# A change to a kernel

A Trainium2 kernel in raw Bass. Each change is traced through the code before it is run; then its result is given, and at the end why.

## The inputs

From the reference program:

~~~python
D_MODEL = 2048
BATCH = 1
SEQ = 256
DEPTH = 1
DN_HEADS = 16
DN_DK = 128
DN_DV = 128
DN_CONV = 4
DN_CHUNK = 64
DN_QK = DN_HEADS * DN_DK
DN_V = DN_HEADS * DN_DV
DA_HEADS = 16
DA_HEAD_DIM = 64
DA_V_DIM = 2 * DA_HEAD_DIM
DA_QK = DA_HEADS * 2 * DA_HEAD_DIM
DA_V = DA_HEADS * DA_V_DIM
Q_BLOCK = 128
D_FF = -(-8 * D_MODEL // (3 * 256)) * 256
DEEPNORM_ALPHA = (2 * DEPTH) ** 0.25
DEEPNORM_BETA = (8 * DEPTH) ** -0.25
LN_EPS = 1e-5
RMS_EPS = 1e-6
IN_SIZES = (DN_QK, DN_QK, DN_V, DN_V, DN_HEADS, DN_HEADS, DA_QK, DA_QK, DA_V, D_MODEL, D_MODEL)
D_IN = sum(IN_SIZES)
kernel_name = 'hybrid_gdn_diffattn_alibi_deepnorm'
_drawn_inputs = setup_inputs
def setup_inputs(seed: int = 0) -> dict:
    key = jax.random.key(seed)
    ks = jax.random.split(key, 16)
    f32 = jnp.float32
    bounds = _partition_bounds()
    def dense(k, shape, fan_in, gain=1.0):
        return jax.random.normal(k, shape, f32) * (gain * fan_in ** -0.5)
    col_scale = np.ones((D_IN,), np.float32)
    col_scale[bounds[2]:bounds[3]] = DEEPNORM_BETA
    col_scale[bounds[8]:bounds[9]] = DEEPNORM_BETA
    x = jax.random.normal(ks[0], (BATCH, SEQ, D_MODEL), f32)
    w_in = dense(ks[1], (DEPTH, D_MODEL, D_IN), D_MODEL) * jnp.asarray(col_scale)
    conv_w = dense(ks[2], (DEPTH, DN_CONV, 2 * DN_QK + DN_V), DN_CONV)
    a_log = jnp.log(jax.random.uniform(ks[3], (DEPTH, DN_HEADS), f32, 1.0, 16.0))
    dt = jnp.exp(jax.random.uniform(ks[4], (DEPTH, DN_HEADS), f32, math.log(1e-3), math.log(1e-1)))
    dt_bias = dt + jnp.log(-jnp.expm1(-dt))
    dn_norm_w = 1.0 + 0.02 * jax.random.normal(ks[5], (DEPTH, DN_DV), f32)
    da_lambda = 0.1 * jax.random.normal(ks[6], (DEPTH, 4, DA_HEAD_DIM), f32)
    da_norm_w = 1.0 + 0.02 * jax.random.normal(ks[7], (DEPTH, DA_V_DIM), f32)
    w_branch_a = dense(ks[8], (DEPTH, DN_V, D_MODEL), DN_V, DEEPNORM_BETA)
    w_branch_b = dense(ks[9], (DEPTH, DA_V, D_MODEL), DA_V, DEEPNORM_BETA)
    w_out = dense(ks[10], (DEPTH, D_MODEL, D_MODEL), D_MODEL, DEEPNORM_BETA)
    ln_g = 1.0 + 0.02 * jax.random.normal(ks[11], (DEPTH, 2, D_MODEL), f32)
    ln_b = 0.02 * jax.random.normal(ks[12], (DEPTH, 2, D_MODEL), f32)
    w_gate = dense(ks[13], (DEPTH, D_MODEL, D_FF), D_MODEL, DEEPNORM_BETA)
    w_up = dense(ks[14], (DEPTH, D_MODEL, D_FF), D_MODEL, DEEPNORM_BETA)
    w_down = dense(ks[15], (DEPTH, D_FF, D_MODEL), D_FF, DEEPNORM_BETA)
    return {'x': x, 'w_in': w_in, 'conv_w': conv_w, 'a_log': a_log, 'dt_bias': dt_bias,
            'dn_norm_w': dn_norm_w, 'da_lambda': da_lambda, 'da_norm_w': da_norm_w,
            'w_branch_a': w_branch_a, 'w_branch_b': w_branch_b, 'w_out': w_out,
            'ln_g': ln_g, 'ln_b': ln_b, 'w_gate': w_gate, 'w_up': w_up, 'w_down': w_down}
def setup_inputs(seed=0):
    import zlib
    import numpy as np
    out = dict(_drawn_inputs(seed))
    spreads = {}
    factors = {'a_log': 3.048, 'dn_norm_w': 8.0, 'da_lambda': 3.354, 'da_norm_w': 8.0}
    for name, (base, spread) in spreads.items():
        noise = np.random.default_rng([zlib.crc32(name.encode()), seed]).standard_normal(out[name].shape)
        drawn = base * np.exp(spread * noise) if base else spread * noise
        out[name] = __import__('jax').numpy.asarray(drawn.astype(out[name].dtype))
    for name, factor in factors.items():
        out[name] = (out[name] * factor).astype(out[name].dtype)
    return out
~~~

## The kernel

This version passes the check below. Parts that the changes do not touch are left out, as marked.

~~~python
import math
from contextlib import ExitStack
import numpy as np
import concourse.bass as bass
from concourse import mybir
F32 = mybir.dt.float32
I32 = mybir.dt.int32
F32R = mybir.dt.float32r
ALU = mybir.AluOpType
ACT = mybir.ActivationFunctionType
X = mybir.AxisListType.X
P = 128
D = 2048
SEQ = 256
TOK = SEQ // P
KC = D // P
HEADS = 16
HB = 4
NB = HEADS // HB
CH = 64
SB = 32
CONV = 4
D_FF = -(-8 * D // (3 * 256)) * 256
NG = 512
TK = 2
CONV_SLOTS = [(8, 10), (16, 18), (24, 26)]
DA_TURN = [(21, 23), (27, 29)]
DA_TURN_FIRST = [(10, 12), (18, 20)]
# ... lines 29 to 34 stand in the diff
ROUNDS = 5
TPG = KC // TK
RING = 4
AHEAD = 3
ALPHA = 2.0 ** 0.25
# ... lines 40 to 44 left out
BODY = 4 * TPG
N_DN, N_DA = 0, NB * BODY
N_GB = N_DA + NB * BODY
N_BR = N_GB + BODY
N_OUT = N_BR + 2 * BODY
N_FFN = N_OUT + BODY
N_TILES = N_FFN + 2 * TPG * FG + 4 * (D_FF // P // TK)
# ... lines 52 to 54 left out
for _n, _w in [("ident", P), ("after", P), ("same", P), ("upto", CH), ("eye", CH), ("incl", CH),
# ... lines 56 to 65 left out
SC = {"beta": (0, 8), "g": (8, 16), "eg": (16, 24), "tail": (24, 32)}
# ... lines 67 to 69 left out
def build(nc, xT, xrow, weights, w_ab, consts, early, params, lam_in, ln_in, out):
    ctx = ExitStack()
    def sb(name, shape, dt=F32):
        return ctx.enter_context(nc.sbuf_tensor(name, shape, dt))
    def sem(name):
        return ctx.enter_context(nc.semaphore(name))
    with ctx:
        act_x = sb("act_x", [P, 2, KC, SEQ], F32R)
        act_a = sb("act_a", [P, 2, KC, SEQ], F32R)
# ... lines 79 to 88 left out
        Tc = tmp("Tc", [P, 8, SB])
        TTc = tmp("TTc", [P, 8, SB])
        Pc = tmp("Pc", [P, 8, SB])
        masks = tmp("masks", [P, 7, SB])
# ... lines 93 to 99 left out
        act_b = sb("act_b", [P, 2, KC, SEQ], F32R)
        gates = sb("gates", [P, 2, TOK, D])
        y = gates[:, 0]
        lnp = gates[:, 1]
        raw = sb("raw", [P, RING, TK, NG])
        whi = sb("whi", [P, RING, TK, NG], F32R)
        wlo = sb("wlo", [P, RING, TK, NG], F32R)
        cst = sb("cst", [P, NCONST])
        par = sb("par", [P, NPARAM])
        scal = sb("scal", [P, NB, NSC])
        cur = sb("cur", [P, NSC])
        cw = sb("cw", [P, 3, HB, CONV])
        sm = sb("sm", [P, 72])
        dsm = sb("dsm", [P, NDS])
        half = sb("half", [P, 8])
        lam = sb("lam", [P, 2])
        g_all = sb("g_all", [P, TOK * HEADS])
        pz = sb("pz", [P, 4, TOK * HEADS])
        lnst = sb("lnst", [P, TOK, 4, 6])
        lnmv = sb("lnmv", [P, TOK, 2])
        hraw = sb("hraw", [P, TOK, NG])
# ... lines 121 to 128 stand in the diff
        def c(name):
            a, b = CONST[name]
            return cst[:, a:b]
        def s_(name):
# ... lines 133 to 137 left out
        C8 = [b[:, 0:8 * SB].rearrange("p (h d) -> p h d", h=8) for b in B]
# ... lines 139 to 152 left out
        w_ab2 = act_a[:, 0, 0:4, :].rearrange("p a b -> p (a b)").rearrange("p (k c) -> p k c", c=4 * HEADS)
# ... lines 154 to 160 left out
        def stay(i):
            return [flat(act_b[:, f, 4 * i:4 * i + 4, :]).rearrange("p (k n) -> p k n", k=TK) for f in range(2)]
# ... lines 163 to 187 left out
        once = """pe_passed pe_ab pe_abT act_ab2 dve_ab2 act_abT dve_two pe_sc0 act_pro dve_pro dve_sc0 act_tot dve_lam act_lam
            dve_x1 pe_x1T act_x1T dve_x1T pe_y act_var act_sig act_xn pro_chain ln_chain""".split()
        counted = """pe_conv dve_conv act_silu dve_cw act_tap
            dve_rows pe_dt act_decay pe_ktok act_sqk dve_ktail pe_kk dve_at dve_t act_tt pe_p dve_p pe_t
            pe_p21 act_p21 pe_x21 act_x21 pe_v dve_v pe_kq dve_qk
# ... lines 193 to 199 stand in the diff
                self.eng, self.sem, self.base, self.n = eng, sm_, base, 0
            def __call__(self, ins):
                self.n += 1
                ins.then_inc(self.sem, 1)
                self.eng.wait_ge(self.sem, self.base + self.n)
        def hi(buf, k, n, t0=0, t1=SEQ):
            return buf[:, 0, bass.ds(k, n), t0:t1]
        def lo(buf, k, n, t0=0, t1=SEQ):
            return buf[:, 1, bass.ds(k, n), t0:t1]
        def ffn_walk(eng, up, down):
            n, g, cnt = N_FFN, 4 * NB + 2 + NB + 2, NB
            up(n, g, cnt, None)
            with eng.Fori(1, 4) as f:
                up(n + 2 * TPG * f, g + f, cnt + f, (act_x, 4 * (f - 1)))
            up(n + 2 * TPG * 4, g + 4, cnt + 4, (act_x, 12))
            n, g, cnt = n + 2 * TPG * 5, g + 5, cnt + 5
            down(0, n, g, TPG, act_x, cnt, (act_b, 0))
            n, g = n + 4 * TPG, g + 2
            up(n, g, cnt, None)
            with eng.Fori(1, 3) as f:
                up(n + 2 * TPG * f, g + f, cnt + f, (act_b, 4 * f))
            up(n + 2 * TPG * 3, g + 3, cnt + 3, (act_b, 12))
            n, g, cnt = n + 2 * TPG * 4, g + 4, cnt + 4
            down(1, n, g, TPG, act_b, cnt, (act_x, 0))
            n, g = n + 4 * TPG, g + 2
            up(n, g, cnt, None)
            up(n + 2 * TPG, g + 1, cnt + 1, (act_x, 4))
            n, g, cnt = n + 4 * TPG, g + 2, cnt + 2
            down(2, n, g, 2 * (FG - 8), act_x, cnt, (act_x, 8))
        block = ctx.enter_context(nc.Block())
        @block.sync
        def _(sp):
# ... lines 232 to 261 left out
            sp.wait_ge(N["dve_oT2"], 1 + HEADS)
            for g in range(2):
                sp.dma_start(xres[g], xrow[g]).then_inc(xres_full[g], 16)
            for i in range(6):
                later(out_m + i)
                if i == 1:
                    sp.wait_ge(N["dve_m"], 1 + NB)
# ... lines 269 to 275 left out
            at = out_m + 6
# ... lines 277 to 287 left out
        def _(pe):
# ... lines 289 to 320 left out
            def prologue(s):
# ... lines 322 to 341 left out
                if s == 8:
                    pe.wait_ge(N["dve_pro"], 1)
                    mm(B[2][:, 0:32], c("same"), g_all[:, :])
                    mm(B[2][:, 32:64], c("after"), g_all[:, :]).then_inc(N["pe_sc0"], 1)
# ... lines 346 to 500 left out
            def da_turn(j, which, half, e, first):
# ... lines 502 to 504 left out
                pe.wait_ge(N["dve_oT2"], 1 + HB * j - (1 if which == 0 and not first else 0))
                for i in range(2):
                    for t in range(TOK):
                        h = 2 * half + i
                        last = nc.tensor.transpose(B[0][:, i * SEQ + t * P:i * SEQ + (t + 1) * P],
                                                   hraw[:, t, h * P:(h + 1) * P], ident)
                last.then_inc(N["pe_qkT"], 1)
            def da_mix(j, s, turning):
                for h, s0 in enumerate(HEAD_SLOTS):
# ... lines 514 to 523 left out
                    if s == s0 + 4:
# ... lines 525 to 527 left out
                        for i in range(3):
                            last = nc.tensor.transpose(B[3][:, i * P:(i + 1) * P], pr[:, 0, i * P:(i + 1) * P], ident)
                        last.then_inc(N["pe_pT"], 1)
                    if s == s0 + 5:
                        pe.wait_ge(N["act_pT"], 1 + HB * j + h + 1)
                        mm(B[3][:, 0:P], pT[:, 0:P], vda[:, 0, h * P:(h + 1) * P])
                        mm(B[3][:, P:2 * P], pT[:, P:2 * P], vda[:, 0, h * P:(h + 1) * P], True, False)
                        mm(B[3][:, P:2 * P], pT[:, 2 * P:3 * P], vda[:, 1, h * P:(h + 1) * P], False, True
                           ).then_inc(N["pe_pv"], 1)
                    if s == s0 + 7:
                        if h == HB - 1 and turning:
                            pe.wait_ge(N["act_qkT"], 1 + 4 * (j + 1) + 2)
                        pe.wait_ge(N["dve_oh2"], 1 + HB * j + h + 1)
                        pe.wait_ge(N["dve_oT2"], 1 + HB * j + h)
                        pe.wait_ge(N["dve_oT"], 1 + 2 * NB)
# ... lines 543 to 549 stand in the diff
                    for i in range(4):
                        last = nc.tensor.transpose(B4[t][:, i, :], hraw[:, t, i * P:(i + 1) * P], ident)
                last.then_inc(N["pe_mT"], 1)
            def body(n, g, a, mixes=(), before=None):
                for i in range(4):
# ... lines 555 to 566 left out
            body(0, 0, act_x, [prologue, lambda s: dn_conv(0, s), lambda s: dn_build(0, s)], x_ready)
            with pe.Fori(1, NB) as j:
                body(j * BODY, 2 * j, act_x, [lambda s: dn_scan(j - 1, s), lambda s: dn_conv(j, s),
# ... lines 570 to 575 left out
            body(N_DA, 2 * NB, act_x, [lambda s: dn_scan(NB - 1, s, True), lambda s: da_turns(0, s, True)])
            with pe.Fori(1, NB) as j:
                body(N_DA + j * BODY, 2 * NB + 2 * j, act_x,
                     [lambda s: da_mix(j - 1, s, True), lambda s: da_turns(j, s, False)])
            body(N_GB, 4 * NB, act_x, [lambda s: da_mix(NB - 1, s, False)])
            def first_up(n, g):
                pe.wait_ge(evac[0], g)
                for t in range(TOK):
                    for f in range(TPG):
                        if f % 2 == 0:
                            pe.wait_ge(N["dve_x1T"], 4 * t + f // 2 + 1)
                        end = half_tile(n + f, ffn_at(f), act_a, TK * f, 0, t, f == 0, f == TPG - 1)
                        if t == 0 and f == 1:
                            turn_x1(0, 3)
                        if t == 0 and f >= 4:
# ... lines 591 to 610 stand in the diff
            def turn_x1(t, cq):
                i = 4 * t + cq
                pe.wait_ge(N["dve_x1"], i + 1)
                if i >= 4:
# ... lines 615 to 619 left out
            for i in range(4):
                pe.wait_ge(evac[i % 2], g0 + NB + i // 2)
                if i < 3:
                    for q in range(TPG):
                        s = i * TPG + q
# ... lines 625 to 631 stand in the diff
                        end = half_tile(m + q, out_at(q), act_x, TK * q, 1, 0, q == 0, q == TPG - 1)
                    end.then_inc(N["pe_y"], 1)
                    for o in range(TPG):
                        q = (o + RING) % TPG
                        half_tile(m + q, out_at(q), act_x, TK * q, 1, 1, o == 0, o == TPG - 1).then_inc(tile_used, 1)
# ... lines 637 to 644 stand in the diff
                    pe.wait_ge(evac[i % 2], g + i // 2)
                    if piece == 2 and i == 3:
                        for t in range(TOK):
                            for q in range(tiles):
                                s = 3 * tiles + q
                                end = half_tile(n + s, end_at(s), buf, TK * q, 1, t, q == 0, q == tiles - 1)
                                if t == 1:
                                    end.then_inc(tile_used, 1)
                                elif q == tiles - 1:
                                    end.then_inc(N["pe_y"], 1)
                        continue
                    for q in range(tiles):
# ... lines 657 to 664 stand in the diff
            def copy(o, i, scale=1.0):
                return nc.scalar.activation(o, i, ACT.Copy, scale=scale)
            def split(n, s):
                if isinstance(n, int) and n + s + AHEAD >= N_TILES:
                    return
                rounds, r = divmod(s + AHEAD, RING)
                act.wait_ge(raw_full[r], (16 // RING) * n + 16 * (rounds + 1))
                act.wait_ge(tile_used, n + s)
                copy(whi[:, r], raw[:, r]).then_inc(hi_done, 1)
            def split_to(m, used, at):
                act.wait_ge(raw_full[m % RING], 16 * (m // RING + 1))
                act.wait_ge(tile_used, used)
                copy(at[0], raw[:, m % RING]).then_inc(hi_done, 1)
            def x_in(i):
                a, b = XP[i]
                act.wait_ge(xt_full[i], 16)
                copy(act_x[:, 0, a:b, :], xt(a, b)).then_inc(x_hi, 1)
            def w_in(i):
                if i < HALVED:
                    act.wait_ge(half_full[i], 16)
                    copy(whi[:, i, 0], raw[:, i, 0]).then_inc(first_hi, 1)
                    act.wait_ge(raw_full[i], 16)
                    copy(whi[:, i, 1], raw[:, i, 1]).then_inc(hi_done, 1)
                else:
                    act.wait_ge(raw_full[i], 16)
                    copy(whi[:, i], raw[:, i]).then_inc(hi_done, 1)
# ... lines 691 to 696 left out
            copy(w_ab2[:, :, 0:2 * HEADS], w_first).then_inc(N["act_ab2"], 1)
            def prologue(s):
                if s == 4:
                    act.wait_ge(N["pe_ab"], 1)
                    copy(oh[0:4 * HEADS, :, :], B[0][0:4 * HEADS, 0:SEQ].rearrange("p (t d) -> p t d", t=TOK)
# ... lines 702 to 753 left out
            def dn_build(j, s):
# ... lines 755 to 775 left out
                if s == 27:
                    act.wait_ge(N["pe_p21"], 1 + j + 1)
                    copy(Pm[CH:P], B8[1][CH:P]).then_inc(N["act_p21"], 1)
                if s == 28:
                    act.wait_ge(N["pe_x21"], 1 + j + 1)
                    copy(TTf[0:CH, :, CH:P], B8[2][0:CH], -1.0).then_inc(N["act_x21"], 1)
            def dn_scan(j, s, alone=False):
                if s == 1:
                    act.wait_ge(N["pe_so"], 1 + 2 * j + 1)
                    copy(S[:, :, :], B4[2]).then_inc(N["act_s"], 1)
                    act.wait_ge(N["pe_so"], 1 + 2 * j + 2)
                    copy(od[:, 0], B4[3]).then_inc(N["act_o0"], 1)
# ... lines 788 to 794 left out
                if s - 1 in OT_SLOTS:
                    t = OT_SLOTS.index(s - 1)
                    act.wait_ge(N["pe_oT"], 1 + 2 * j + t + 1)
                    copy(hi(act_a, HB * j, HB, t * P, (t + 1) * P), B4[2 + t if alone else 0]).then_inc(N["act_oT"], 1)
# ... lines 799 to 834 left out
            def da_mix(j, s):
                for h, s0 in enumerate(HEAD_SLOTS):
                    if s == s0 + 1:
                        act.wait_ge(N["dve_mx"], 1 + HB * j + h + 1)
                        for r, (a, b) in enumerate([(0, P), (P, 3 * P)]):
                            for m in range(2):
                                i = 2 * r + m
                                last = nc.scalar.activation(pr[:, m, a:b], pr[:, m, a:b], ACT.Exp,
                                                            bias=sm[:, 28 + i:29 + i], accum_out=sm[:, 32 + i:33 + i])
                        last.then_inc(N["act_exp"], 1)
                for h, s0 in enumerate(HEAD_SLOTS):
                    if s == s0 + 4:
                        act.wait_ge(N["pe_pT"], 1 + HB * j + h + 1)
                        act.wait_ge(N["pe_pv"], 1 + HB * j + h)
                        copy(pT[:, :], B[3][:, 0:3 * P]).then_inc(N["act_pT"], 1)
                    if s == s0 + 5:
                        act.wait_ge(N["pe_pv"], 1 + HB * j + h + 1)
                        for t in range(TOK):
                            last = nc.scalar.activation(pr[:, 1, t * P:(t + 1) * P], B[3][:, t * P:(t + 1) * P],
                                                        ACT.Square, accum_out=sm[:, 40 + t:41 + t])
                        last.then_inc(N["act_oss"], 1)
                    if s == s0 + 7:
                        act.wait_ge(N["pe_oT2"], 1 + HB * j + h + 1)
                        copy(hi(act_b, HB * j + h, 1), B[0][:, 0:SEQ].unsqueeze(1)).then_inc(N["act_oT2"], 1)
# ... lines 859 to 866 left out
            def gates_late(s):
                if 24 <= s < 30:
                    a, i = divmod(s - 24, 4)
                    if s == 24:
                        act.wait_ge(evac[0], 4 * NB + 2)
                        act.wait_ge(evac[1], 4 * NB + 1)
# ... lines 873 to 891 stand in the diff
                nc.scalar.activation(yv, yv, ACT.Identity, bias=sm[:, 60 + t:61 + t], scale=sm[:, 58 + t:59 + t]
                                     ).then_inc(N["act_xn"], 1)
            def split_x1(t, cq):
                i = 4 * t + cq
                act.wait_ge(N["pe_x1T"], i + 1)
                copy(act_a[:, 0, 4 * cq:4 * cq + 4, t * P:(t + 1) * P], B4[i % 4]).then_inc(N["act_x1T"], 1)
            def split_ffn(f):
                split_to(N_FFN + f, N_FFN + f - TPG + 1, ffn_at(f))
# ... lines 900 to 906 stand in the diff
            split_ffn(1)
            for cq in range(4):
                normalize(0, 0, cq)
            for f in range(2, 6):
# ... lines 911 to 920 left out
            for f in range(8, 12):
                split_ffn(f)
            def up(n, g, cnt, place):
                first = isinstance(n, int) and n == N_FFN
# ... lines 925 to 932 stand in the diff
                        for t in range(TOK):
                            last = nc.scalar.activation(vda[:, t, :], pg[0][t][:, :], ACT.Silu)
                        last.then_inc(evac[0], 1)
            def down(piece, n, g, tiles, buf, cnt, place):
                for s in range(4 * tiles):
                    if piece < 2:
# ... lines 939 to 946 stand in the diff
                    normalize(1, t, cq)
        @block.gpsimd
        def _(pool):
            G = nc.gpsimd
            ch = Chain(pool, N["pool_chain"], 1)
# ... lines 952 to 961 left out
            for j in range(NB + 1):
                if j > 0:
                    pool.wait_ge(N["dve_qs"], 1 + j)
                    root(d_("rs"), d_("qs")).then_inc(N["pool_rs"], 1)
                if j < NB:
                    pool.wait_ge(N["dve_ss"], 1 + j + 1)
                    ch(root(d_("rk"), d_("ss")))
                    G.tensor_tensor(d_("rinv"), d_("rk"), d_("ss"), ALU.mult).then_inc(N["pool_rinv"], 1)
        @block.vector
        def _(dve):
            V = nc.vector
            def tt(o, a, b, op):
                return V.tensor_tensor(o, a, b, op)
            def ts(o, a, s1, op0, s2=None, op1=None):
                if op1 is None:
                    return V.tensor_scalar(o, a, s1, None, op0)
                return V.tensor_scalar(o, a, s1, s2, op0, op1)
            def stt(o, a, s, b, op0, op1):
                return V.scalar_tensor_tensor(out=o, in0=a, scalar=s, in1=b, op0=op0, op1=op1)
# ... lines 981 to 989 left out
            def split(n, s):
                if isinstance(n, int) and n + s + AHEAD >= N_TILES:
                    return
                r = (s + AHEAD) % RING
                dve.wait_ge(hi_done, n + s + AHEAD + 1)
                dve.wait_ge(tile_used, n + s)
                tt(wlo[:, r], raw[:, r], whi[:, r], ALU.subtract).then_inc(lo_done, 1)
            def split_to(m, used, at):
                dve.wait_ge(hi_done, m + 1)
                dve.wait_ge(tile_used, used)
                tt(at[1], raw[:, m % RING], at[0], ALU.subtract).then_inc(lo_done, 1)
            pro = Chain(dve, N["pro_chain"])
            V.memset(warm, 0.0).then_inc(zeros, 1)
            V.memset(T[:, :, :], 0.0)
            def x_in(i):
                a, b = XP[i]
                dve.wait_ge(x_hi, i + 1)
                tt(act_x[:, 1, a:b, :], xt(a, b), act_x[:, 0, a:b, :], ALU.subtract).then_inc(x_lo, 1)
            def w_in(i):
                if i < HALVED:
                    dve.wait_ge(first_hi, i + 1)
                    tt(wlo[:, i, 0], raw[:, i, 0], whi[:, i, 0], ALU.subtract).then_inc(first_lo, 1)
                    dve.wait_ge(hi_done, i + 1)
                    tt(wlo[:, i, 1], raw[:, i, 1], whi[:, i, 1], ALU.subtract).then_inc(lo_done, 1)
                else:
                    dve.wait_ge(hi_done, i + 1)
                    tt(wlo[:, i], raw[:, i], whi[:, i], ALU.subtract).then_inc(lo_done, 1)
# ... lines 1017 to 1024 left out
            def prologue(s):
# ... lines 1026 to 1049 left out
                if s == 6:
# ... lines 1051 to 1062 left out
                    for t in range(TOK):
                        a = slice(t * HEADS, (t + 1) * HEADS)
                        pro(stt(g_all[:, a], e[:, a], -1.0, pz[:, 3, 0:HEADS], ALU.mult, ALU.mult))
                        g0 = SC["g"][0] + 4 * t
                        pro(V.tensor_copy(scal[:, :, g0:g0 + 4], g_all[:, a].rearrange("p (j h) -> p j h", h=HB)))
                    dve.wait_ge(N["act_lam"], 3)
                    ts(lam[:, 0:1], lam[:, 0:1], lam[:, 1:2], ALU.subtract, LAMBDA_INIT, ALU.add).then_inc(N["dve_pro"], 1)
                if s == 9:
                    dve.wait_ge(N["act_tot"], 1)
            def dn_conv(j, s):
# ... lines 1073 to 1078 left out
                for kind, slots in enumerate(CONV_SLOTS):
# ... lines 1080 to 1084 left out
                    for back in range(1, CONV):
                        for i in range(2):
# ... lines 1087 to 1089 left out
                            ins = stt(dst, B[0][:, i * SEQ:(i + 1) * SEQ - back], w, dst, ALU.mult, ALU.add)
                        if back == CONV - 1:
                            ins.then_inc(N["dve_conv"], 1)
                        else:
                            link(ins)
            def dn_build(j, s, ch):
# ... lines 1096 to 1099 left out
                if s == 13:
# ... lines 1101 to 1106 left out
                    seed(d_("rk"), d_("ss")).then_inc(N["dve_ss"], 1)
# ... lines 1108 to 1115 left out
                if s == 16:
# ... lines 1117 to 1122 left out
                    V.transpose(flat(Tc[:, :, :]), flat(TTc[:, :, :])).then_inc(N["dve_t"], 1)
                if 17 <= s < 17 + 2 * ROUNDS:
                    r, odd = divmod(s - 17, 2)
                    if not odd:
# ... lines 1127 to 1129 left out
                        else:
                            V.tensor_copy(Pc[:, :, :], C8[1]).then_inc(N["dve_p"], 1)
                    else:
                        dve.wait_ge(N["pe_t"], 1 + ROUNDS * j + r + 1)
                        if r < ROUNDS - 1:
                            ch(tt(TTc[:, :, :], TTc[:, :, :], C8[2], ALU.subtract))
                            V.transpose(flat(Tc[:, :, :]), flat(TTc[:, :, :])).then_inc(N["dve_t"], 1)
                        else:
                            for q in (0, 2):
                                a, b = (slice((q + o) * SB, (q + o + 1) * SB) for o in range(2))
                                ins = ts(TTf[a, :, b], C8[2][a], -1.0, ALU.mult)
                            ch(ins)
                            V.transpose(T[SB:CH, :, 0:SB], TTf[0:SB, :, SB:CH]).then_inc(N["dve_t"], 1)
                if s == 25:
                    ch(tt(decm[:, :, :], decm[:, :, :], rep(c("same"), 8), ALU.mult))
                if s in (20, 22):
                    t = (s - 20) // 2
                    dve.wait_ge(N["pe_v"], 1 + 2 * j + t + 1)
                    if t == 0:
                        dve.wait_ge(N["pool_rinv"], 1 + j + 1)
# ... lines 1150 to 1155 left out
            def dn_scan(j, s, ch, alone=False):
# ... lines 1157 to 1173 left out
                if s == 6:
# ... lines 1175 to 1181 left out
                    seed(d_("rs"), d_("qs")).then_inc(N["dve_qs"], 1)
                if s == 10:
                    dve.wait_ge(N["pool_rs"], 1 + j + 1)
# ... lines 1185 to 1187 left out
                if s - 1 in OT_SLOTS:
                    t = OT_SLOTS.index(s - 1)
                    dve.wait_ge(N["act_oT"], 1 + 2 * j + t + 1)
                    tt(lo(act_a, HB * j, HB, t * P, (t + 1) * P), B4[2 + t if alone else 0],
                       hi(act_a, HB * j, HB, t * P, (t + 1) * P), ALU.subtract).then_inc(N["dve_oT"], 1)
# ... lines 1193 to 1209 left out
            def da_mix(j, s, ch):
# ... lines 1211 to 1214 left out
                for h, s0 in enumerate(HEAD_SLOTS):
                    if s == s0:
                        dve.wait_ge(N["pe_s"], 1 + HB * j + h + 1)
                        dve.wait_ge(N["act_oss"], 1 + HB * j + h)
                        for m in range(2):
                            ins = stt(pr[:, m, :], c("negdist"), sm[:, 44 + h:45 + h], B[1 + m][:, 0:3 * P],
                                      ALU.mult, ALU.add)
                        ins.then_inc(N["dve_s1"], 1)
                        dve.wait_ge(N["dve_s1"], 1 + HB * j + h + 1)
                        V.tensor_reduce(sm[:, 24:26], pr[:, :, 0:P], X, ALU.max)
                        ch(V.tensor_reduce(sm[:, 26:28], pr[:, :, P:3 * P], X, ALU.max))
                        ts(sm[:, 28:32], sm[:, 24:28], -1.0, ALU.mult).then_inc(N["dve_mx"], 1)
                    if s == s0 + 2:
                        dve.wait_ge(N["act_exp"], 1 + HB * j + h + 1)
                        ch(V.reciprocal(sm[:, 36:40], sm[:, 32:36]))
                        ch(ts(sm[:, 37:40:2], sm[:, 37:40:2], lam[:, 0:1], ALU.mult))
                        for r, (a, b) in enumerate([(0, P), (P, 3 * P)]):
                            ins = ts(pr[:, 1, a:b], pr[:, 1, a:b], sm[:, 37 + 2 * r:38 + 2 * r], ALU.mult)
                        ch(ins)
                        for r, (a, b) in enumerate([(0, P), (P, 3 * P)]):
                            ins = stt(pr[:, 0, a:b], pr[:, 0, a:b], sm[:, 36 + 2 * r:37 + 2 * r], pr[:, 1, a:b],
                                      ALU.mult, ALU.subtract)
                        ins.then_inc(N["dve_pd"], 1)
                    if s == s0 + 5:
# ... lines 1239 to 1242 left out
                        ch(tt(oh[:, :, :], B[3][:, 0:SEQ].rearrange("p (t d) -> p t d", t=TOK), bc(sm[:, 48:50], P),
# ... lines 1244 to 1246 left out
                    if s == s0 + 7:
                        dve.wait_ge(N["act_oT2"], 1 + HB * j + h + 1)
                        tt(lo(act_b, HB * j + h, 1), B[0][:, 0:SEQ].unsqueeze(1), hi(act_b, HB * j + h, 1), ALU.subtract
                           ).then_inc(N["dve_oT2"], 1)
            body(N_DA, [chained("scan_chain", SCAN_LINKS * (NB - 1), dn_scan, NB - 1, SCAN_LINKS,
                                alone=True)])
            with dve.Fori(1, NB) as j:
                body(N_DA + BODY * j, [chained("da_chain", DA_LINKS * (j - 1), da_mix, j - 1, DA_LINKS)])
            body(N_GB, [chained("da_chain", DA_LINKS * (NB - 1), da_mix, NB - 1, DA_LINKS)])
            def turn_rows(cnt, place):
                buf, k = place
                for t in range(TOK):
# ... lines 1259 to 1273 stand in the diff
                    if s == 2 * TPG - 1:
                        dve.wait_ge(tile_used, n + s + 1)
                        for t in range(TOK):
                            ins = tt(vda[:, t, :], pg[1][t][:, :], gates[:, 1, t, bass.ds(NG * j, NG)], ALU.mult)
                        ins.then_inc(evac[1], 1)
                        dve.wait_ge(evac[1], 4 * NB + 2 + j + 1)
                        tt(hraw[:, :, :], hraw[:, :, :], vda[:, :, :], ALU.add).then_inc(N["dve_m"], 1)
            dve.wait_ge(N["act_sig"], 6)
            branch(N_BR, 0, False)
            with dve.Fori(1, NB) as j:
                branch(N_BR + 2 * TPG * j, j, True)
            for g in range(3):
                for q in range(TPG):
                    s = g * TPG + q
                    if s < 2 * TPG + 5:
                        split(N_OUT, s)
                    else:
                        split_to(N_OUT + s + AHEAD, N_OUT + s, out_at(s - 2 * TPG - 5))
                    if s == 1:
                        turn_rows(NB - 1, (act_x, 4 * (NB - 1)))
# ... lines 1294 to 1298 left out
                for t in range(TOK):
                    ins = stt(y[:, t, g * NG:(g + 1) * NG], xres[g % 2][:, t, :], ALPHA, pg[g % 2][t][:, :],
                              ALU.mult, ALU.add)
                ins.then_inc(evac[g % 2], 1)
                dve.wait_ge(evac[g % 2], 4 * NB + 2 + NB + g // 2 + 1)
                for t in range(TOK):
                    ins = V.bn_stats(lnst[:, t, g, :], y[:, t, g * NG:(g + 1) * NG])
                ins.then_inc(xres_used, 1)
            lnc = Chain(dve, N["ln_chain"])
            def moments(t):
                lnc(V.bn_aggr(lnmv[:, t, :], lnst[:, t, :, :].rearrange("p g s -> p (g s)")))
# ... lines 1310 to 1318 left out
            def split_x1(t, cq):
                i = 4 * t + cq
                dve.wait_ge(N["act_x1T"], i + 1)
                tt(act_a[:, 1, 4 * cq:4 * cq + 4, t * P:(t + 1) * P], B4[i % 4],
                   act_a[:, 0, 4 * cq:4 * cq + 4, t * P:(t + 1) * P], ALU.subtract).then_inc(N["dve_x1T"], 1)
            def split_ffn(f):
                split_to(N_FFN + f, N_FFN + f - TPG + 1, ffn_at(f))
            def last_group(t):
                yv = y[:, t, 3 * NG:4 * NG]
                ins = stt(yv, xres[1][:, t, :], ALPHA, pg[1][t][:, :], ALU.mult, ALU.add)
                if t == 1:
                    ins.then_inc(evac[1], 1)
                    dve.wait_ge(evac[1], 4 * NB + 2 + NB + 2)
                else:
                    lnc(ins)
                lnc(V.bn_stats(lnst[:, t, 3, :], yv))
# ... lines 1335 to 1353 left out
            dve.wait_ge(tile_used, N_FFN)
# ... lines 1355 to 1363 left out
                split_x1(1, cq)
            for f in range(8, 12):
                split_ffn(f)
            def up(n, g, cnt, place):
# ... lines 1368 to 1378 stand in the diff
                dve.wait_ge(N["dve_m"], 1 + cnt + 1)
                dve.sem_inc(evac[1], 1)
            def down_half(piece, n, g, i, tiles, cnt, place):
# ... lines 1382 to 1389 stand in the diff
                        ins = stt(yv, yv, ALPHA if piece == 0 else 1.0, pg[e][t][:, :], ALU.mult, ALU.add)
                    ins.then_inc(evac[e], 1)
            def down_last(n, g, tiles, cnt, place):
                for i in range(4):
                    for q in range(tiles):
                        s = i * tiles + q
                        if i < 3:
                            split_to(n + s + AHEAD, n + s, end_at(s + AHEAD))
                        if s == 1:
                            turn_rows(cnt - 1, place)
                    if i == 2:
                        for s in range(3 * tiles, 4 * tiles - AHEAD):
                            split_to(n + s + AHEAD, n + 3 * tiles, end_at(s + AHEAD))
                    if i < 3:
                        dve.wait_ge(tile_used, n + (i + 1) * tiles)
                    for t in range(TOK):
                        if i == 3 and t == 0:
                            dve.wait_ge(N["pe_y"], 2)
                        if i == 3 and t == 1:
                            dve.wait_ge(tile_used, n + 4 * tiles)
                        yv = y[:, t, i * NG:(i + 1) * NG]
                        ins = stt(yv, yv, 1.0, pg[i % 2][t][:, :], ALU.mult, ALU.add)
                        if i < 3 and t == 1:
                            ins.then_inc(evac[i % 2], 1)
                            dve.wait_ge(evac[i % 2], g + i // 2 + 1)
                        else:
                            lnc(ins)
                        if i == 3:
                            lnc(V.bn_stats(lnst[:, t, i, :], yv))
# ... lines 1419 to 1422 left out
                    if i < 3:
                        for t in range(TOK):
                            ins = V.bn_stats(lnst[:, t, i, :], y[:, t, i * NG:(i + 1) * NG])
                        lnc(ins)
# ... lines 1427 to 1464 left out
def kernel(**inputs):
# ... lines 1466 to 1471 left out
    at = {"q": 0, "k": qkv, "v": 2 * qkv, "z": 3 * qkv}
# ... lines 1473 to 1523 left out
~~~

## The check

Each version is built for the chip and then run in the instruction-level simulator with its race detector on. The run must end, and the outputs must be finite and agree with the reference within bounds. A version can fail by a data race, a semaphore race, a deadlock, NaN or inf, wrong values, a read of memory that it has not written, or a refusal by the build. The simulator fills memory that was never written with NaN and refuses most reads of bytes that still belong to an earlier tile.

## Change 1, to the kernel above

~~~diff
--- before.py
+++ after.py
@@ -29,6 +29,8 @@
 HEAD_SLOTS = [0, 6, 12, 18]
 CONV_LINKS, BUILD_LINKS, SCAN_LINKS, DA_LINKS = 12, 14, 7, 65
 OT_SLOTS = (12, 14)
+TURN = range(1, 7)
+TURN_HI = 8
 XP = [(0, 2), (2, 4), (4, 8), (8, 12), (12, 16)]
 HALVED = 2
 WARM = 5
@@ -121,8 +123,10 @@
         qT = sb("qT", [P, HB, SEQ])
         kT = sb("kT", [P, HB, SEQ])
         vda = sb("vda", [P, TOK, NG])
-        pr = sb("pr", [P, 2, 3 * P])
-        pT = sb("pT", [P, 3 * P])
+        soft = sb("soft", [P, 9 * P])
+        pr = soft[:, 0:6 * P].rearrange("p (m n) -> p m n", m=2)
+        pT = soft[:, 6 * P:9 * P]
+        turned = soft[:, 0:4 * SEQ].rearrange("p (c s) -> p c s", c=4)
         oh = sb("oh", [P, TOK, P])
         pg = [[ctx.enter_context(nc.psum_tensor(f"pg{a}{t}", [P, NG], F32)) for t in range(TOK)] for a in range(2)]
         B = [ctx.enter_context(nc.psum_tensor(f"B{i}", [P, NG], F32)) for i in range(4)]
@@ -193,7 +197,7 @@
             pe_z dve_vn pe_so act_s act_o0 pe_ks dve_r pe_o1 dve_o1 pe_qtok act_osq act_sqq
             dve_oh pe_oT act_oT dve_oT
             pe_qkT act_qkT pe_s dve_s1 dve_mx act_exp dve_pd pe_pT act_pT pe_pv act_oss dve_oh2 pe_oT2
-            act_oT2 dve_oT2 dve_m pe_mT act_mT dve_mT dve_qs pool_rs dve_ss pool_rinv pool_chain conv_chain build_chain scan_chain da_chain""".split()
+            act_oT2 dve_oT2 dve_m pe_mT dve_turn act_mT dve_mT dve_qs pool_rs dve_ss pool_rinv pool_chain conv_chain build_chain scan_chain da_chain""".split()
         N = {n: sem(n) for n in once + counted}
         class Chain:
             def __init__(self, eng, sm_, base=0):
@@ -543,7 +547,7 @@
                         for t in range(TOK):
                             last = nc.tensor.transpose(B[0][:, t * P:(t + 1) * P], oh[:, t, :], ident)
                         last.then_inc(N["pe_oT2"], 1)
-            def turn_rows(cnt):
+            def turn_rows(cnt, n):
                 pe.wait_ge(N["dve_m"], 1 + cnt + 1)
                 pe.wait_ge(N["dve_mT"], 1 + cnt)
                 for t in range(TOK):
@@ -591,20 +595,18 @@
                             turn_x1(1, f - 4)
                         if t == 1:
                             end.then_inc(tile_used, 1)
-            def pair_of_groups(n, g, regs, after, x1=False):
+            def pair_of_groups(n, g, regs, x1=False):
                 if x1:
                     first_up(n, g)
                 for i in range(1 if x1 else 0, 2):
                     pe.wait_ge(evac[i], g)
                     for q in range(TPG):
                         gemm_tile(n + i * TPG + q, q, regs[i], TK * q, i, q == TPG - 1)
-                        if i == 0 and q == 1 and after:
-                            after()
             pe.wait_ge(N["dve_oT2"], 1 + HEADS)
             g0 = 4 * NB + 2
-            pair_of_groups(N_BR, g0, (act_a, act_b), None)
+            pair_of_groups(N_BR, g0, (act_a, act_b))
             with pe.Fori(1, NB) as j:
-                pair_of_groups(N_BR + 2 * TPG * j, g0 + j, (act_a, act_b), lambda: turn_rows(j - 1))
+                pair_of_groups(N_BR + 2 * TPG * j, g0 + j, (act_a, act_b))
             def merged_ready(s):
                 if s in (0, TPG - 2):
                     pe.wait_ge(N["dve_mT"], 1 + NB - (s == 0))
@@ -625,7 +627,7 @@
                         merged_ready(s)
                         gemm_tile(N_OUT + s, s, act_x, TK * q, i % 2, q == TPG - 1)
                         if s == 1:
-                            turn_rows(NB - 1)
+                            turn_rows(NB - 1, 0)
                 else:
                     m = N_OUT + 3 * TPG
                     for q in range(TPG):
@@ -637,8 +639,7 @@
                         if o >= 5:
                             turn_x1(0, o - 5)
             def up(n, g, cnt, place):
-                pair_of_groups(n, g, (act_a, act_a), (lambda: turn_rows(cnt - 1)) if place else None,
-                               isinstance(n, int) and n == N_FFN)
+                pair_of_groups(n, g, (act_a, act_a), isinstance(n, int) and n == N_FFN)
             def down(piece, n, g, tiles, buf, cnt, place):
                 pe.wait_ge(N["dve_mT"], 1 + cnt - 1)
                 for i in range(4):
@@ -657,8 +658,8 @@
                         if piece == 2 and i == 0 and q == tiles - 2:
                             pe.wait_ge(N["dve_mT"], 1 + cnt)
                         gemm_tile(n + tiles * i + q, tiles * i + q, buf, TK * q, i % 2, q == tiles - 1)
-                        if i == 0 and q == 1:
-                            turn_rows(cnt - 1)
+                        if piece == 2 and i == 0 and q == 1:
+                            turn_rows(cnt - 1, 1)
             ffn_walk(pe, up, down)
         @block.scalar
         def _(act):
@@ -873,19 +874,22 @@
                     g = gates[:, a, :, NG * i:NG * i + NG]
                     nc.scalar.activation(g, g, ACT.Sigmoid).then_inc(N["act_sig"], 1)
             body(N_GB, gb_evac, [lambda s: da_mix(NB - 1, s), gates_late])
-            def turn_rows(cnt, place):
+            def turn_rows(n, place):
                 buf, k = place
-                act.wait_ge(N["pe_mT"], 1 + cnt + 1)
+                act.wait_ge(N["pe_mT"], 1 + n + 1)
                 for t in range(TOK):
                     copy(hi(buf, k, 4, t * P, (t + 1) * P), B4[t]).then_inc(N["act_mT"], 1)
+            def split_turned(n, place):
+                act.wait_ge(N["dve_turn"], 1 + n + 1)
+                copy(hi(*place, 4), turned).then_inc(N["act_mT"], 2)
             def pair_of_groups(n, after):
                 for s in range(2 * TPG):
                     split(n, s)
-                    if s == 1 and after:
+                    if s == TURN_HI and after:
                         after()
             pair_of_groups(N_BR, None)
             with act.Fori(1, NB) as j:
-                pair_of_groups(N_BR + 2 * TPG * j, lambda: turn_rows(j - 1, (act_x, 4 * (j - 1))))
+                pair_of_groups(N_BR + 2 * TPG * j, lambda: split_turned(j - 1, (act_x, 4 * (j - 1))))
             def normalize(i, t, cq):
                 act.wait_ge(N["act_var"], TOK * i + t + 1)
                 yv = y[:, t, cq * NG:(cq + 1) * NG]
@@ -900,7 +904,7 @@
             for s in range(2 * TPG + 5):
                 split(N_OUT, s)
                 if s == 1:
-                    turn_rows(NB - 1, (act_x, 4 * (NB - 1)))
+                    turn_rows(0, (act_x, 4 * (NB - 1)))
             for q in range(TPG):
                 split_to(N_OUT + 3 * TPG + q, N_OUT + min(2 * TPG + 5 + q, 3 * TPG), out_at(q))
             split_ffn(0)
@@ -925,8 +929,8 @@
                 for s in range(TPG - 1 if first else 0, 2 * TPG):
                     if not first or s > TPG:
                         split(n, s)
-                    if s == 1 and place:
-                        turn_rows(cnt - 1, place)
+                    if s == TURN_HI and place:
+                        split_turned(cnt - 2, place)
                     if s == TPG - 1:
                         act.wait_ge(tile_used, n + TPG)
                         act.wait_ge(N["dve_m"], 1 + cnt)
@@ -939,8 +943,10 @@
                         split(n, s)
                     elif s + AHEAD < 4 * tiles:
                         split_to(n + s + AHEAD, n + min(s, 3 * tiles), end_at(s + AHEAD))
-                    if s == 1:
-                        turn_rows(cnt - 1, place)
+                    if piece < 2 and s == TURN_HI:
+                        split_turned(cnt - 2, place)
+                    if piece == 2 and s == 1:
+                        turn_rows(1, place)
             ffn_walk(act, up, down)
             for t in range(TOK):
                 for cq in range(4):
@@ -1259,15 +1265,31 @@
                     dve.wait_ge(N["act_mT"], 1 + 2 * cnt + t + 1)
                     ins = tt(lo(buf, k, 4, t * P, (t + 1) * P), B4[t], hi(buf, k, 4, t * P, (t + 1) * P), ALU.subtract)
                 ins.then_inc(N["dve_mT"], 1)
-            def branch(n, j, turned):
+            blocks_in = hraw[:, :, :].rearrange("p t (c b x) -> p t c b x", c=4, x=SB)
+            blocks_out = turned.rearrange("p c (t a x) -> p t c a x", t=TOK, x=SB)
+            def turn_blocks(cnt, s, place):
+                if s == TURN[0]:
+                    dve.wait_ge(N["dve_m"], 1 + cnt + 1)
+                    dve.wait_ge(N["act_mT"], 1 + 2 * cnt)
+                if s in TURN:
+                    at = 3 * (s - TURN[0])
+                    for i in range(at, min(at + 3, 16)):
+                        a, b = divmod(i, 4)
+                        ins = V.transpose(blocks_out[b * SB:(b + 1) * SB, :, :, a, :],
+                                          blocks_in[a * SB:(a + 1) * SB, :, :, b, :])
+                    if s == TURN[-1]:
+                        ins.then_inc(N["dve_turn"], 1)
+                if s == TURN_HI + 1:
+                    dve.wait_ge(N["act_mT"], 1 + 2 * cnt + 2)
+                    tt(lo(*place, 4), turned, hi(*place, 4), ALU.subtract).then_inc(N["dve_mT"], 1)
+            def branch(n, j, turn):
                 for s in range(2 * TPG):
                     split(n, s)
-                    if s == 1 and turned:
-                        turn_rows(j - 1, (act_x, 4 * (j - 1)))
+                    if turn:
+                        turn_blocks(j - 1, s, (act_x, 4 * (j - 1)))
                     if s == TPG - 1:
                         dve.wait_ge(tile_used, n + s + 1)
                         dve.wait_ge(N["pe_qkT"], 1 + 4 * NB)
-                        dve.wait_ge(N["pe_mT"], 1 + j)
                         for t in range(TOK):
                             ins = tt(hraw[:, t, :], pg[0][t][:, :], gates[:, 0, t, bass.ds(NG * j, NG)], ALU.mult)
                         ins.then_inc(evac[0], 1)
@@ -1368,11 +1390,11 @@
                 first = isinstance(n, int) and n == N_FFN
                 for s in range(TPG + 1 if first else 0, 2 * TPG):
                     split(n, s)
-                    if s == 1 and place:
-                        turn_rows(cnt - 1, place)
+                    if place:
+                        turn_blocks(cnt - 1, s, place)
                 dve.wait_ge(tile_used, n + 2 * TPG)
                 dve.wait_ge(evac[0], g + 1)
-                dve.wait_ge(N["pe_mT"], 1 + cnt)
+                dve.wait_ge(N["pe_mT"], 1 + 1)
                 for t in range(TOK):
                     ins = tt(hraw[:, t, :], pg[1][t][:, :], vda[:, t, :], ALU.mult)
                 ins.then_inc(N["dve_m"], 1)
@@ -1382,8 +1404,8 @@
                 for e in range(2):
                     for q in range(tiles):
                         split(n + 2 * tiles * i, e * tiles + q)
-                        if i == e == 0 and q == 1:
-                            turn_rows(cnt - 1, place)
+                        if i == 0:
+                            turn_blocks(cnt - 1, e * tiles + q, place)
                     dve.wait_ge(tile_used, n + 2 * tiles * i + (e + 1) * tiles)
                     for t in range(TOK):
                         yv = y[:, t, (2 * i + e) * NG:(2 * i + e + 1) * NG]
~~~

### Trace

1. Hunks in order.
- Constants: `TURN` = 1..6, `TURN_HI` = 8.
- SBUF: `pr` and `pT` become views of `soft` [128, 1152]; `turned` [128, 4, 256] is its columns 0:1024. The size is unchanged (768 + 384).
- New counted semaphore `dve_turn`.
- PE: `turn_rows(cnt, n)` gains an unused `n`. The calls in `pair_of_groups` and in `down` pieces 0 and 1 go, with their waits on `dve_m` and `dve_mT`. The N_OUT call and the piece 2 call stay.
- ACT: `turn_rows` waits `pe_mT` at 1+n+1; new `split_turned` waits `dve_turn`, copies `turned` to hi, adds 2 to `act_mT`.
- DVE: new `turn_blocks` (16 `V.transpose` from `hraw` to `turned`, then the lo subtract); `branch` loses its `pe_mT` wait; `up` waits `pe_mT` at 2; `down_half` calls `turn_blocks`.

2. Numbers. KC = 16, TPG = 8, NB = 4, D_FF = 5632. The definition of `FG` is left out; `ffn_walk` has 5+4+2 = 11 `up` calls, so piece 2 has tiles = 2·(11−8) = 6. The seeding of counted semaphores to 1 is in lines left out; the "1 +" waits imply it.

3. `pe_mT`. Only two increments remain: N_OUT gives 2, piece 2 gives 3. ACT waits `1 + n + 1` = 2 for n = 0 and 3 for n = 1. DVE `up` waits 2, met from N_OUT on. All three values are reachable, each by one increment.

4. `dve_turn`. Does ACT's index match DVE's count?
- Branch j = 1, 2, 3: DVE raises it to 2, 3, 4; `split_turned(j - 1)` waits j+1 = 2, 3, 4.
- `up` with cnt = 4 has no place. cnt = 5..8 raise it to 5..8; `split_turned(cnt - 2)` waits 1+(cnt−2)+1 = cnt.
- `down(0)` has cnt = 9: value 9, wait 9. `up` cnt 9 has no place; cnt 10, 11, 12 give 10, 11, 12.
- `down(1)` has cnt = 13: value 13. `up` 13 has none; `up` 14 gives 14. Piece 2 uses PE.
The counts agree on every trip.

5. `act_mT` and `dve_mT`. Each turn c (0..14) adds 2 to `act_mT` and 1 to `dve_mT`, in the order c = 0,1,2 (blocks), 3 (PE), 4..13 (blocks), 14 (PE). `turn_blocks(c)` waits 1+2c at s = 1 and 1+2c+2 at s = 9. For c = 0: 1, then 3. For c = 4: 9, then 11. A jump by 2 lands on 3+2c exactly. PE's `turn_rows(3)` waits `dve_mT` 4, produced at s = 9 of branch 3; `turn_rows(14)` waits 15, produced in `up` 14. `down_last`'s `turn_rows(14)` waits 30 and 31, which ACT's two single increments give from 29.

6. Layout. `blocks_in[p,t,c,b,x]` = `hraw[p,t,c*128+b*32+x]`; `blocks_out[p,t,c,a,x]` = `turned[p,c,t*128+a*32+x]`. For (a,b), the input is partitions 32a.., block b; the output is partitions 32b.., block a; both walk (t,c,x), 8 blocks of 32. So `turned[32b+x, c, t*128+32a+y]` = `hraw[32a+y, t, c*128+32b+x]`, the transpose that `B4[t][:, i, :]` held. s = 1..5 cover i = 0..14, s = 6 covers i = 15: all 1024 columns on all 128 partitions are written before `dve_turn`. The Trainium skill, "VectorE: DVE Perf Modes", states that DVE transposes 32×32 blocks into SBUF; each operand here has 32 partitions at 0, 32, 64 or 96, float32, three free dims. The unchanged `V.transpose(T[SB:CH, :, 0:SB], TTf[0:SB, :, SB:CH])` is likewise a quadrant-crossing strided operand. Whether the builder takes a four-dimensional transpose operand is not shown. Each transpose has one input; the subtract's two inputs both start at partition 0, so the quadrant hang does not arise.

7. Aliasing of `soft`. First write of `turned` is in branch 1. Last users of `pr`/`pT`: ACT's Square into `pr[:, 1]` (`act_oss`) and PE's matmuls on `pT` (`pe_pv`) for head 15. ACT's later copy increments `act_oT2` after waiting `pe_oT2`, and DVE waits `act_oT2` at 17 in `da_mix` before branch 0. PE matmuls complete in program order and the ACT queue is FIFO, so that wait covers both. `pr` is not used again in the printed code.

8. Reads of `hraw` by the transposes. The write ends in `.then_inc(N["dve_m"], 1)`: branch j−1 gives 1+j, and `turn_blocks(j-1)` waits 1+(j−1)+1. In `up` with cnt = 5: previous `up` gave 6, the wait is 1+4+1 = 6. Closed by that wait.

9. Overwrite of `hraw` after the transposes: same engine; is a wait in between?
- `up`: the write follows s = 9, whose wait on `act_mT` 3+2c comes from ACT's copy, which waited `dve_turn`. Ordered.
- `branch`: the write is at s = 7, before the s = 9 wait. Between the last transpose (s = 6, after `split(n,6)`) and the write stand `split(n,7)` with `hi_done` ≥ n+11 and `tile_used` ≥ n+7, then `tile_used` ≥ n+8 and `pe_qkT`. `hi_done` n+11 comes from ACT `split(n,7)`, which precedes ACT's `dve_turn` wait at s = 8. PE's tile n+7 needs `lo_done` of `split(n,4)`, issued before the transposes of s = 4..6. No semaphore path joins those transposes to the write; the removed `pe_mT` wait had this role. What remains is DVE queue order: the Trainium skill, "PSUM — Partial Sum Buffer", states that the VectorE queue is strict FIFO, and the warning in "VectorE: DVE Perf Modes" concerns read-after-write. This is write-after-read with one DVE subtract in between. Unchanged code has the same kind: `V.transpose(flat(Tc), flat(TTc))` then `tt(TTc, ...)`, but there `pe_t` intervenes, so it decides nothing. How the race detector treats it is not shown; the point stays open as a possible race, first at j = 1.

10. Overwrite of `turned`. ACT's read of turn c−1 is covered by the `act_mT` 1+2c wait at s = 1. DVE's own subtract of turn c−1 read it; in `branch` and `up`, later self-waits (`evac[1]`, `dve_m`) on subsequent DVE instructions stand between. The 16 transposes write disjoint blocks.

11. `hraw` against PE reads. `up` cnt 4 waits `pe_mT` 2, covering N_OUT's transposes. After piece 2's transposes no write of `hraw` is printed.

12. Writes of hi/lo against PE reads of the old `act_x`/`act_b`. ACT's copy at s = 8 follows `tile_used` ≥ n+8, later than the former s = 1 point. In `up` after `down(1)`, `(act_x, 4)` was last read in `down(0)`. In `down(0)` the place is `act_b`, the gemm reads `act_x`. No overlap.

13. PE reads of new hi/lo. `down(0)` waits `dve_mT` 9: turns 0..7, chunks 0..15 of `act_x` from c = 4..7. `down(1)` waits 13: c = 8..11, `act_b` 0..15. Piece 2 waits 15, then 16 before q = 4: c = 12, 13 then 14. `merged_ready` waits 4 then 5. All reads are covered, including what the removed PE waits gave.

14. Deadlock. DVE s = 6 increments `dve_turn` after needing `hi_done` n+10 (ACT `split(n,6)`). ACT s = 8 waits for it. DVE s = 9 needs ACT `split(n,9)`, after the copy. PE's second group needs `evac[1]` of the prior pair and `lo_done` from DVE. In `down_half` s = 8, 9 fall at e = 1, q = 0, 1. No cycle forms.

15. Weighing. Counts, layout and cross-engine order all close. Two risks remain: the branch write of `hraw` at s = 7 after same-engine transposes, held by queue order with `split(n, 7)` between, and builder acceptance of the four-dimensional transpose. The riskiest cross-engine access, ACT's read of `turned`, is closed by `act.wait_ge(N["dve_turn"], 1 + n + 1)`. No fault is certain from the printed lines; a pass is forecast, with a data race as the next likeliest result.

Verdict before the run: it passes the check (chance of passing: 62 in 100).

### Result

The version failed with a data race.

~~~text
RaceCondition: Single-core race (core 0)
WRITE(hraw) without proper synchronization with prior op READ(hraw) which is DVE instruction #1152, but this WRITE is only synchronized with DVE instructions through #1151.
Prior Instruction I-12705 : DVE StreamTranspose out=[dt.float32@soft_set+36928:[[1152, 32], [128, 2], [256, 4], [1, 32]]] in=[dt.float32@hraw_set+65568:[[1024, 32], [128, 8], [1, 32]]] 
Current Instruction I-12729 : DVE TensorTensor out=[dt.float32@hraw_set:[[1024, 128], [1, 512]]] in=[dt.float32@pg00_set:[[512, 128], [1, 512]], dt.float32@gates_set:R[DVE_tmp_12734][[8192, 128], [1, 512]]] op=AluOpType.mult 
~~~

## Trying a fix

Step 9 found this fault: the write of `hraw` from `pg00` is the branch product at `s == TPG - 1`. Read #1152 decodes to `i` = 9, the first transpose of `s` = 4, just past `split(n, 4)`, so "through #1151" matches. The repair can supply a wait for `dve_turn`.

~~~diff
--- before.py
+++ after.py
@@ -1291,4 +1291,5 @@
                         dve.wait_ge(tile_used, n + s + 1)
                         dve.wait_ge(N["pe_qkT"], 1 + 4 * NB)
+                        dve.wait_ge(N["dve_turn"], 1 + j)
                         for t in range(TOK):
                             ins = tt(hraw[:, t, :], pg[0][t][:, :], gates[:, 0, t, bass.ds(NG * j, NG)], ALU.mult)
~~~

Branch `j` raises `dve_turn` to 1 + j on its last transpose at `s` = 6, so the wait at `s` = 7 covers all sixteen reads; at `j` = 0 the likely seed of 1 meets it. No deadlock arises, since the increment is already queued. In `up`, the `act_mT` wait at `s` = 9 already orders the write. What remains is a later race in the FFN turns that this stop hid. Chance of passing: 86 in 100.

The patched version passed the check.

The run confirms that the wait for `dve_turn` at `s == TPG - 1` orders the write of `hraw`, and that `up` needs no further wait; the patched version was not run on a chip. It cures the fault and keeps the whole change. That `dve_turn` starts at 1 was a guess at left-out lines; the pass bears it out.

## Why change 1 failed

The rule comes from the message: a Vector write needs a semaphore path or an explicit drain between it and earlier Vector reads of the same bytes. Before the change PE read `hraw`, and the removed `dve.wait_ge(N["pe_mT"], 1 + j)` gave that path.

Harm on a chip is not settled. The Trainium skill, "VectorE: DVE Perf Modes", models an instruction that changes start quadrant as held until earlier ones finish; that would hold `split(n, 7)`, which starts at partition 0, behind the last transpose, which starts at partition 96, and the write comes after `split(n, 7)`.

The trace in hindsight. Step 9 found the right pair and the right horizon: "No semaphore path joins those transposes to the write". It then left the point "open as a possible race".

Step 15 went wrong in the weighing. It listed the write as a risk, "held by queue order with `split(n, 7)` between", but its forecast of a pass rested on queue order counting as ordering for the race detector, which step 9 had said was not shown.

The printed code pointed the other way. The diff removes the `pe_mT` wait guarding this write and puts nothing in its place. The kernel also waits on its own engine's semaphores routinely (`Chain`, `dve_s1`, `evac[1]`), and the one similar write-after-read case that step 9 cited had `pe_t` between. The missing path should have ranked first.

The second risk named, the four-dimensional transpose, was no fault: the patched version keeps it and passes. The counts in steps 3 to 5 and 13 recount correctly, and step 9 was right that `up` is ordered by its `act_mT` wait.

To carry over. When the reader of a buffer moves onto the engine that later overwrites it, and the old cross-engine wait is removed, check that a semaphore path still runs, or an explicit drain stands, from the last read to the overwrite. In raw Bass under this race detector, the queue order of the Vector engine does not count as that path.
